# A change to a kernel

A Trainium2 kernel in raw Bass. Each change is traced through the code before it is run; then its result is given, and at the end why.

## The inputs

From the reference program:

~~~python
D_MODEL = 1024
BATCH = 1
SEQ = 1024
DEPTH = 2
DEC_BATCH = 8
DEC_SEQ = 4
PAST_LEN = 2048
PAGE_SIZE = 128
N_A = DEPTH // 2
N_B = DEPTH - N_A
POOL_WINDOWS = (2, 4, 8, 16)
N_POOL_GROUPS = len(POOL_WINDOWS)
W_A = 2 * D_MODEL
GW = W_A // N_POOL_GROUPS
POOL_BUF = max(POOL_WINDOWS) - 1
HEAD_DIM = 64
N_HEADS = D_MODEL // HEAD_DIM
W_B = N_HEADS * HEAD_DIM
Q_BLOCK = 128
EPS = 1e-6
NEG = -1e30
F_BIAS_CENTER = 3.0
kernel_name = 'yoco_pool_forgetting_attention_step'
_drawn_inputs = setup_inputs
def setup_inputs(seed: int = 0) -> dict:
    key = jax.random.key(seed)
    ks = jax.random.split(key, 24)
    f32 = jnp.float32
    n_pages = PAST_LEN // PAGE_SIZE
    n_used = DEC_BATCH * n_pages
    n_phys = n_used + n_used // 4
    nrm = lambda k, s, sc: jax.random.normal(k, s, f32) * sc
    page_table = jax.random.permutation(ks[0], n_phys)[:n_used].reshape(DEC_BATCH, n_pages).astype(jnp.int32)
    kv_w = jnp.concatenate([
        nrm(ks[1], (D_MODEL, 2 * W_B), D_MODEL ** -0.5),
        nrm(ks[2], (D_MODEL, N_HEADS), 0.1 * D_MODEL ** -0.5)], axis=1)
    return {
        'x_prompt': nrm(ks[3], (BATCH, SEQ, D_MODEL), 1.0),
        'x_sample': nrm(ks[4], (DEC_BATCH, DEC_SEQ, D_MODEL), 1.0),
        'state_pool': nrm(ks[5], (N_A, DEC_BATCH, POOL_BUF, W_A), 1.0),
        'cache_k': nrm(ks[6], (n_phys, PAGE_SIZE, N_HEADS, HEAD_DIM), 1.0),
        'cache_v': nrm(ks[7], (n_phys, PAGE_SIZE, N_HEADS, HEAD_DIM), 1.0),
        'cache_logf': jax.nn.log_sigmoid(F_BIAS_CENTER + nrm(ks[8], (n_phys, PAGE_SIZE, N_HEADS), 0.5)),
        'page_table': page_table,
        'c_prompt': nrm(ks[9], (BATCH, D_MODEL), 1.0),
        'c_sample': nrm(ks[10], (DEC_BATCH, D_MODEL), 1.0),
        'ada_w': nrm(ks[11], (DEPTH, D_MODEL, 3 * D_MODEL), 0.5 * D_MODEL ** -0.5),
        'ada_b': nrm(ks[12], (DEPTH, 3 * D_MODEL), 0.02),
        'pre_g': 1.0 + nrm(ks[13], (DEPTH, D_MODEL), 0.05),
        'post_g': 1.0 + nrm(ks[14], (DEPTH, D_MODEL), 0.05),
        'a_in_w': nrm(ks[15], (N_A, D_MODEL, 2 * W_A), D_MODEL ** -0.5),
        'a_grp_w': nrm(ks[16], (N_A, N_POOL_GROUPS, GW, GW), GW ** -0.5),
        'a_scale': 1.0 + nrm(ks[17], (N_A, W_A), 0.1),
        'a_out_w': nrm(ks[18], (N_A, W_A, D_MODEL), W_A ** -0.5),
        'kv_g': 1.0 + nrm(ks[19], (D_MODEL,), 0.05),
        'kv_w': kv_w,
        'f_b': F_BIAS_CENTER + nrm(ks[20], (N_HEADS,), 0.5),
        'b_in_w': nrm(ks[21], (N_B, D_MODEL, 2 * W_B), D_MODEL ** -0.5),
        'b_out_w': nrm(ks[22], (N_B, W_B, D_MODEL), W_B ** -0.5),
    }
def setup_inputs(seed=0):
    import zlib
    import numpy as np
    out = dict(_drawn_inputs(seed))
    spreads = {}
    factors = {'cache_logf': 3.233, 'post_g': 2.787}
    for name, (base, spread) in spreads.items():
        noise = np.random.default_rng([zlib.crc32(name.encode()), seed]).standard_normal(out[name].shape)
        drawn = base * np.exp(spread * noise) if base else spread * noise
        out[name] = __import__('jax').numpy.asarray(drawn.astype(out[name].dtype))
    for name, factor in factors.items():
        out[name] = (out[name] * factor).astype(out[name].dtype)
    return out
~~~

## The kernel

This version passes the check below. Parts that the changes do not touch are left out, as marked.

~~~python
from contextlib import ExitStack
import concourse.bass as bass
from concourse import mybir
ALU = mybir.AluOpType
ACT = mybir.ActivationFunctionType
AX_X = mybir.AxisListType.X
F32 = mybir.dt.float32
F32R = mybir.dt.float32r
I32 = mybir.dt.int32
P = 128
D = 1024
KD = D // P
SEQ = 1024
QB = SEQ // P
NB = 8
NT = 4
NS = NB * NT
T = SEQ + NS
TT = QB + 1
# ... lines 20 to 22 left out
KA = W_A // P
# ... lines 24 to 29 left out
NCOND = 1 + NB
NH = 16
HD = 64
NP = NH // 2
PAGE = 128
NPG = 16
PAST = NPG * PAGE
NR = NH * NT
EPS = 1e-6
NEG = -1e30
BANK = 512
RAW = 2
SPL = 2
# ... lines 43 to 45 left out
QUAD = 32
TOKEN_GROUPS = ((0, 1, 2), (3, 4, 5), (6, 7, 8))
def rows_of(i):
    return P if i < QB else NS
# ... lines 50 to 64 left out
    dve.tensor_tensor(w["lo"][:, 0, 0:kt, :], w["raw"][:, 0, 0:kt, :], w["hi"][:, 0, 0:kt, :].bitcast(F32),
                      ALU.subtract).then_inc(w["split"], 1)
# ... lines 67 to 72 left out
        raw, hi, lo = (w[n][:, j % r, 0:kt, :] for n, r in (("raw", RAW), ("hi", SPL), ("lo", SPL)))
# ... lines 74 to 82 left out
        raw, high, low = (w[n][:, j % r, 0:kt, :] for n, r in (("raw", RAW), ("hi", SPL), ("lo", SPL)))
# ... lines 84 to 89 left out
def product(pe, w, j, kt, acc, act_hi, act_lo, k0, first=True, last=True, moving_ready=None):
    pe.wait_ge(w["split"], j + 1)
    hi, lo = w["hi"], w["lo"]
# ... lines 93 to 95 left out
        for s, (wt, act) in enumerate(((hi, act_hi), (hi, act_lo), (lo, act_hi))):
# ... lines 97 to 104 left out
def build(nc, x_prompt, x_sample, state_pool, cache_k, cache_v, cache_logf, page_table, c_prompt,
# ... lines 106 to 113 left out
    class Arena:
        def __init__(self, at):
            self.at = at
        def take(self, name, shape, dt=F32):
            n = size[dt]
            for d in shape[1:]:
                n *= d
            t = nc.alloc_sbuf_tensor_at(name, shape, dt, offset=self.at)
            self.at = (self.at + n + 31) // 32 * 32
            assert self.at <= top, (name, self.at - top)
            return t
    stage_sems = []
    def sem(name):
        stage_sems.append(nc.alloc_semaphore(name))
        return stage_sems[-1]
# ... lines 129 to 131 left out
    s_xout = [nc.alloc_semaphore(f"s_xout{i}") for i in range(2)]
# ... lines 133 to 138 left out
    gate_d = scratch("gate_d", (2, NCOND, D))
    g_d = scratch("g_d", (KA, P, T))
    x1_d = scratch("x1_d", (TT, P, D))
# ... lines 142 to 144 left out
    og_d = scratch("og_d", (NP, P, T))
# ... lines 146 to 149 left out
    yp = y_prompt.rearrange("a (t p) d -> p (a t) d", p=P)
    ys = y_sample.rearrange("b t d -> (b t) d")
# ... lines 152 to 160 left out
    ident = keep.take("ident", [P, P])
# ... lines 162 to 169 left out
    act_at = keep.at
    actH = keep.take("actH", [P, KA, T], F32R)
    actL_at = keep.at
    actL = keep.take("actL", [P, KA, T], F32R)
    free = keep.at
# ... lines 175 to 178 left out
    ps = ctx.enter_context(nc.psum_tensor("ps", [P, 8, BANK], F32))
# ... lines 180 to 190 left out
    def chainer(name):
        s, n = sem(name), [0]
        def link(eng, ins):
            n[0] += 1
            ins.then_inc(s, 1)
            eng.wait_ge(s, n[0])
        return link
    def b_t(ap):
        return ap[:, :, 1:NCOND].unsqueeze(3).broadcast_to([P, KD, NB, NT])
    class NormedTranspose:
# ... lines 201 to 218 left out
        def pe(self, pe, x_tok, x_ready, x_count, lo=0, hi=None):
            nt, hi = len(self.targets), len(self.rounds) if hi is None else hi
# ... lines 221 to 247 left out
        def pool(self, pool, lo=0, hi=None):
# ... lines 249 to 251 left out
        def dve(self, dve, link, lo=0, hi=None):
            tmp, hi = self.tmp, len(self.rounds) if hi is None else hi
# ... lines 254 to 276 left out
            for k0, A, B in self.targets:
                hi, lo = (x[:, k0:k0 + KD, SEQ:T] for x in (actH, actL))
                v = t.rearrange("p (k b t) -> p k b t", k=KD, b=NB)
                s4 = src.rearrange("p (k b t) -> p k b t", k=KD, b=NB)
                for k in range(KD):
                    if B is not None:
                        bc = A[:, k, 1:NCOND].unsqueeze(2).broadcast_to([P, NB, NT])
                        ins = dve.tensor_tensor(v[:, k], s4[:, k], bc, ALU.mult)
# ... lines 285 to 287 left out
                if B is not None:
                    for k in range(KD):
                        bc = B[:, k, 1:NCOND].unsqueeze(2).broadcast_to([P, NB, NT])
                        ins = dve.tensor_tensor(v[:, k], v[:, k], bc, ALU.add)
# ... lines 292 to 295 left out
    def stage_entry():
# ... lines 297 to 310 left out
        ss = a.take("ss1", [P, TT])
        rstd = a.take("rstd1", [P, TT])
        SLOT = T * 4
# ... lines 314 to 320 left out
        junk = Arena(actL_at + (KD + 2) * SLOT).take("junk1", [P, D])
# ... lines 322 to 350 left out
        s_x = [sem(f"s_x{i}") for i in range(3)]
# ... lines 352 to 355 left out
        s_ss_init, s_ss, s_var, s_std, s_xn = (sem(n) for n in ("s_ss_init", "s_ss", "s_var", "s_std", "s_xn"))
# ... lines 357 to 360 left out
        s_sz, s_g = sem("s_sz"), sem("s_g")
        s_gout = [sem(f"s_gout{i}") for i in range(2)]
        link, plink = chainer("dve_chain1"), chainer("pool_chain1")
# ... lines 364 to 368 left out
        with nc.Block() as block:
            @block.sync
            def _(sp):
# ... lines 372 to 410 left out
            def _(pool):
                pool.memset(ident[:, :], 0.0).then_inc(s_id, 1)
                pool.wait_ge(s_id, 1)
                pool.affine_select(out=ident[:, :], in_=ident[:, :], compare_op=ALU.not_equal, fill=1.0,
                                   base=0, pattern=[[-1, P]], channel_multiplier=1).then_inc(s_const, 1)
                pool.memset(scT[:, :, :], 0.0).then_inc(s_const, 1)
                for t in range(HIST):
                    pool.memset(inv[:, t:t + 1], 1.0 / (t + 1)).then_inc(s_inv, 1)
                split_range(pool, w, jobs, 0, 2)
                normed.pool(pool)
                pool.wait_ge(normed.turned, len(normed.rounds) + 1)
                for i in range(2):
                    pool.memset(U[:, i, 0:HIST], 0.0).then_inc(s_pad, 1)
                    pool.memset(win[:, i, :], 0.0).then_inc(s_pad, 1)
                split_range(pool, w, jobs, 2, len(jobs))
            @block.tensor
            def _(pe):
# ... lines 428 to 515 left out
            def _(act):
# ... lines 517 to 524 left out
                for q, tiles in enumerate(X3):
                    act.wait_ge(s_x[q], 32 if q == 2 else 16)
                    for i in tiles:
# ... lines 528 to 530 left out
                        act.activation(junk[0:r, :], x_tok[0:r, i, :], ACT.Square,
                                       accum_out=ss[0:r, i:i + 1]).then_inc(s_ss, 1)
# ... lines 533 to 592 left out
            def _(dve):
                def add_bias(n):
                    r = n * (KD + 1) + KD
                    row = ada[r % 3][:, 0:BANK]
# ... lines 597 to 599 left out
                def modulation(n, l):
# ... lines 601 to 605 left out
                    for q in range(2):
                        k = slice(4 * q, 4 * q + 4)
                        ins = dve.scalar_tensor_tensor(
# ... lines 609 to 635 left out
                for n, (kind, gr, i) in enumerate(kinds):
                    j = gr * GT + i
                    u = U[:, j % 2]
                    if kind == "u":
# ... lines 640 to 647 left out
                        while step < size_w:
                            lo = 2 * step - 1
# ... lines 650 to 707 left out
    class GroupTranspose:
# ... lines 709 to 776 left out
        def dve_sample(self, dve, link):
# ... lines 778 to 785 left out
            for k0, A, B in self.targets:
                hi, lo = (x[:, k0:k0 + KD, SEQ:T] for x in (actH, actL))
                for k in range(KD):
                    if B is not None:
                        bc = A[:, k, 1:NCOND].unsqueeze(2).broadcast_to([P, NB, NT])
                        ins = dve.tensor_tensor(v[:, k], s4[:, k], bc, ALU.mult)
# ... lines 792 to 794 left out
                if B is not None:
                    for k in range(KD):
                        bc = B[:, k, 1:NCOND].unsqueeze(2).broadcast_to([P, NB, NT])
                        ins = dve.tensor_tensor(v[:, k], v[:, k], bc, ALU.add)
# ... lines 799 to 801 left out
    def stage_token_out(layer, mat, nk, load, x_src, targets):
# ... lines 803 to 805 left out
        mov = Arena(a.at).take(f"mov_{tag}", [P, 4, T])
        y = a.take(f"y_{tag}", [P, 3, D])
        x_in = a.take(f"x_in_{tag}", [P, 3, D])
        G = a.take(f"G_{tag}", [P, 2, D])
        postg_at = a.at
        postg = a.take(f"postg_{tag}", [P, D])
        junk = Arena(postg_at).take(f"junk_{tag}", [P, D])
        tmp = a.take(f"tmp_{tag}", [P, 4, 3 * P])
        ss = a.take(f"ss_{tag}", [P, 2, TT])
        rstd = a.take(f"rstd_{tag}", [P, 2, TT])
        jobs = [mat[k * P:(k + 1) * P, :].rearrange("p (a n) -> p a n", a=KD) for g in TOKEN_GROUPS for k in range(nk)]
        s_in = [sem(f"s_in_{tag}{i}") for i in range(4)]
        s_high, s_low = sem(f"s_high_{tag}"), sem(f"s_low_{tag}")
        s_g, s_gs, s_G, s_init = (sem(f"{n}_{tag}") for n in ("s_gin", "s_gsin", "s_G", "s_init"))
        s_x = [sem(f"s_x{i}_{tag}") for i in range(3)]
        s_y, s_ya, s_yd = (sem(f"{n}_{tag}") for n in ("s_y", "s_ya", "s_yd"))
        s_ss, s_ss2, s_var, s_std = (sem(f"{n}_{tag}") for n in ("s_ss", "s_ss2", "s_var", "s_std"))
        s_scaled, s_new, s_xn, s_out = sem(f"s_scaled_{tag}"), sem(f"s_new_{tag}"), sem(f"s_xn_{tag}"), s_xout[layer]
        link = chainer(f"dve_chain_{tag}")
        normed = GroupTranspose(tag, targets, tmp) if targets else None
        each = 2 if targets else 1
        with nc.Block() as block:
            @block.sync
            def _(sp):
                for g, tiles in enumerate(TOKEN_GROUPS):
                    for k in range(nk):
                        stream_weight(sp, w, g * nk + k, jobs[g * nk + k])
                        if g == 0:
                            if k >= 4:
                                sp.wait_ge(s_low, k - 3)
                            sp.dma_start(mov[:, k % 4], load[k]).then_inc(s_in[k % 4], 16)
                        if g == 0 and k == 4:
                            sp.dma_start(G[:, 0, :], gate_d[layer, 0:1, :].broadcast_to([P, D])).then_inc(s_g, 16)
                            sp.dma_start(postg[:, :], post_g[layer:layer + 1, :].broadcast_to([P, D])).then_inc(s_g, 16)
                            for b in range(NB):
                                sp.dma_start(G[b * NT:(b + 1) * NT, 1, :],
                                             gate_d[layer, 1 + b:2 + b, :].broadcast_to([NT, D])).then_inc(s_gs, 16)
                        if k == nk - (1 if g == 0 else 2):
                            if g == 0:
                                sp.wait_ge(s_low, nk)
                            elif normed:
                                sp.wait_ge(normed.turned, g * KD)
                            else:
                                sp.wait_ge(s_new, 3 * g)
                            for i, t in enumerate(tiles):
                                sp.dma_start(x_in[0:rows_of(t), i, :], x_src(t)).then_inc(s_x[i], 16)
            @block.gpsimd
            def _(pool):
                split_weights(pool, w, jobs)
                if normed:
                    normed.pool(pool, len(TOKEN_GROUPS) - 1)
            @block.tensor
            def _(pe):
                for g, tiles in enumerate(TOKEN_GROUPS):
                    for k in range(nk):
                        j = g * nk + k
                        pe.wait_ge(w["split"], j + 1)
                        if g == 0:
                            pe.wait_ge(s_low, k + 1)
                        hi, lo = (w[n][:, j % SPL].rearrange("p a n -> p (a n)") for n in ("hi", "lo"))
                        for i, t in enumerate(tiles):
                            n, at = 3 * g + i, slice(t * P, t * P + rows_of(t))
                            if k == 0 and n >= 4:
                                pe.wait_ge(s_ya, n - 3)
                                pe.wait_ge(s_yd, n - 3)
                                if normed and i == 0 and g >= 2:
                                    pe.wait_ge(normed.full, len(targets) * KD * (g - 1))
                            for s, (act, wt) in enumerate(((actH, hi), (actH, lo), (actL, hi))):
                                for c in range(2):
                                    mm = pe.matmul(ps[0:rows_of(t), 2 * (n % 4) + c, :], act[:, k, at],
                                                   wt[:, c * BANK:(c + 1) * BANK],
                                                   start=k == 0 and s == 0, stop=k == nk - 1 and s == 2)
                            if i < 2 and k == nk - 1:
                                mm.then_inc(s_y, 1)
                        mm.then_inc(w["used"], 1)
                        if normed and g and 5 <= k < 5 + KD:
                            normed.pe(pe, g - 1, k - 5, x_in, s_xn)
                if normed:
                    g = len(TOKEN_GROUPS) - 1
                    for k in range(KD):
                        normed.pe(pe, g, k, x_in, s_xn)
                    normed.pe_sample(pe, x_in)
# ... lines 888 to 893 left out
            def _(act):
# ... lines 895 to 900 left out
                for g, tiles in enumerate(TOKEN_GROUPS):
# ... lines 902 to 907 left out
                    for i, t in enumerate(tiles):
# ... lines 909 to 914 left out
                        act.activation(junk[0:r, :], y[0:r, i, :], ACT.Square,
                                       accum_out=ss[0:r, 0, t:t + 1]).then_inc(s_ss, 1)
# ... lines 917 to 919 left out
                    for i, t in enumerate(tiles):
                        r, n = rows_of(t), 3 * g + i
                        act.wait_ge(s_new, n + 1)
                        if normed:
# ... lines 924 to 926 left out
                            act.activation(junk[0:r, :], y[0:r, i, :], ACT.Square,
                                           accum_out=ss[0:r, 1, t:t + 1]).then_inc(s_ss2, 1)
# ... lines 929 to 936 left out
            def _(dve):
# ... lines 938 to 980 left out
    def stage_projections():
# ... lines 982 to 1006 left out
        link, alink = chainer("dve_chain4"), chainer("act_chain4")
# ... lines 1008 to 1020 left out
        with nc.Block() as block:
            @block.sync
            def _(sp):
                with nc.allow_non_contiguous_dma(reason="one value a head"):
                    sp.dma_start(fb[:, :], f_b.rearrange("(h a) -> h a", a=1)).then_inc(s_fb, 16)
                sp.dma_start(pt[:, :], page_table.rearrange("(a b) g -> a (b g)", a=1)).then_inc(s_pt, 16)
                sp.wait_ge(s_pt, 16)
                reg = sp.alloc_register("page4")
                for j, src in enumerate(jobs):
                    stream_weight(sp, w, j, src)
                    for t in range(4 * j, min(4 * j + 4, NB * NPG)):
                        sp.reg_load(reg, pt[0:1, t:t + 1])
                        page = bass.ds(sp.snap(reg, min_val=0, max_val=n_phys - 1), 1)
                        sp.dma_start(LF[:, t % NPG, t // NPG * NH:(t // NPG + 1) * NH],
                                     cache_logf[page].rearrange("a k h -> (a k) h")).then_inc(s_lfc, 16)
                sp.wait_ge(s_lfc, 16 * NB * NPG)
            @block.gpsimd
            def _(pool):
                split_weights(pool, w, jobs)
            @block.tensor
            def _(pe):
                late = None
                for n, x in enumerate(kinds):
                    if n >= 2:
                        was = kinds[n - 2]
                        if was[0] == "f":
                            pe.wait_ge(s_fx, 1)
                        else:
                            pe.wait_ge(s_o, order[was] + 1)
                    product(pe, w, n, KD, acc[n % 2], actH, actL, 0 if x[0] in "kvf" else KD)
                    if late:
                        pe.wait_ge(s_o, order[late] + 1)
                        rows.pe(pe, turn[late], o[:, order[late] % 2])
                    late = x if x[0] in "kv" else None
                pe.wait_ge(s_lf, 1)
                pe.wait_ge(s_F, 1)
                pe.wait_ge(s_o, len(tiles))
                for i in range(TT):
                    r = rows_of(i)
                    mm = pe.transpose(ps[0:r, 0, i * NH:(i + 1) * NH], lfT[:, i * P:i * P + r], ident[0:NH, 0:NH])
                for i in range(QB):
                    mm = pe.transpose(ps[:, 0, (TT + i) * NH:(TT + i + 1) * NH], F[:, i * P:(i + 1) * P],
                                      ident[0:NH, 0:NH])
                mm.then_inc(s_lT, 1)
            @block.scalar
            def _(act):
                split_first_high(act, w, jobs[0])
                late = None
                for n, x in enumerate(kinds):
                    if x[0] == "f":
                        act.wait_ge(s_fx, 1)
                        alink(act, act.activation(fe[:, :], fx[:, :], ACT.Abs))
                        alink(act, act.activation(fe[:, :], fe[:, :], ACT.Exp, scale=-1.0))
                        act.activation(fe[:, :], fe[:, :], ACT.Ln, bias=1.0).then_inc(s_fe, 1)
                        continue
                    m = order[x]
                    act.wait_ge(w["used"], n + 1)
                    if outs_before[x]:
                        act.wait_ge(s_oout[m % 2], 16 * outs_before[x])
                    if m >= 2 and tiles[m - 2][0] in "kv":
                        act.wait_ge(rows.turned, 3 * (turn[tiles[m - 2]] + 1))
                    dst, src = as_thirds(o[:, m % 2]), thirds(acc[n % 2])
                    if x[0] == "z":
                        act.activation(dst, src, ACT.Silu).then_inc(s_o, 1)
                    elif x[0] == "q":
                        act.activation(dst, src, ACT.Copy, scale=HD ** -0.5).then_inc(s_o, 1)
                    else:
                        act.copy(dst, src).then_inc(s_o, 1)
                    if late:
                        store_rows(act, late)
                    late = x if x[0] in "kv" else None
                    if x[0] in store:
                        act.wait_ge(s_o, m + 1)
                        act.dma_start(store[x[0]][x[1]], o[:, m % 2]).then_inc(s_oout[m % 2], 16)
                act.wait_ge(s_F, 1)
                act.wait_ge(s_lrow, 1)
                act.dma_start(negF_d, fe[:, 0:SEQ]).then_inc(s_lout, 16)
                act.dma_start(lfp, lrow[:, 0:QB, :]).then_inc(s_lout, 16)
                act.dma_start(lfs, lrow[0:NS, QB, :]).then_inc(s_lout, 16)
                act.wait_ge(s_lout, 48)
                for i in range(2):
                    act.wait_ge(s_oout[i], 16 * count[i])
                    act.wait_ge(s_tout[i], 32 * NP)
            @block.vector
            def _(dve):
                split_first_low(dve, w, jobs[0])
                dve.memset(F[:, :], 1.0).then_inc(s_ones, 1)
                for n, x in enumerate(kinds):
                    if x[0] == "f":
                        dve.wait_ge(w["used"], n + 1)
                        dve.wait_ge(s_fb, 16)
                        dve.tensor_scalar(as_thirds(fx[:, :]), acc[n % 2][0:NH, :, 0:CH], fb[:, 0:1], None,
                                          ALU.add).then_inc(s_fx, 1)
                        dve.wait_ge(s_fe, 1)
                        dve.wait_ge(s_fx, 1)
                        link(dve, dve.tensor_scalar(fx[:, :], fx[:, :], 0.0, None, ALU.min))
                        dve.tensor_tensor(lfT[:, :], fx[:, :], fe[:, :], ALU.subtract).then_inc(s_lf, 1)
                        dve.wait_ge(s_lf, 1)
                        dve.wait_ge(s_ones, 1)
                        link(dve, dve.tensor_tensor_scan(fx[:, 0:SEQ], F[:, :], lfT[:, 0:SEQ], 0.0,
                                                         op0=ALU.mult, op1=ALU.add))
                        link(dve, dve.tensor_scalar(fe[:, 0:SEQ], fx[:, 0:SEQ], -1.0, None, ALU.mult))
                        dve.tensor_copy(F[:, :], fx[:, 0:SEQ]).then_inc(s_F, 1)
                    elif x[0] in "kv":
                        t = turn[x]
                        if t >= 2:
                            dve.wait_ge(s_tout[t % 2], 32 * (t // 2))
                        rows.dve(dve, t, tk[:, t % 2])
                dve.wait_ge(s_lT, 1)
                link(dve, dve.tensor_copy(lrow[:, 0:QB, :], ps[:, 0, 0:QB * NH].rearrange("p (i h) -> p i h", h=NH)))
                link(dve, dve.tensor_copy(lf_s[:, :], ps[0:NS, 0, QB * NH:TT * NH]))
                link(dve, dve.tensor_copy(Ftok[:, :, :], ps[:, 0, TT * NH:(TT + QB) * NH].rearrange(
                    "p (i h) -> p i h", h=NH)))
                dve.tensor_copy(lrow[0:NS, QB, :], lf_s[:, :]).then_inc(s_lrow, 1)
    def stage_attention():
        a = Arena(act_at)
        HG, QUAD = 4, 32
# ... lines 1138 to 1164 left out
        B = a.take("B", [P, 2, PAST + NS])
# ... lines 1166 to 1175 left out
        X = b.take("X", [NS, NB, NH])
# ... lines 1177 to 1181 left out
        LT, G = B[:, 0, 0:PAST + NT], B[:, 1, :]
# ... lines 1183 to 1198 left out
        def row(R, u):
# ... lines 1200 to 1222 left out
        s_lT5, s_LT, s_X, s_newf, s_G, s_Gd = (sem(n) for n in ("s_lT5", "s_LT", "s_X", "s_newf", "s_G", "s_Gd"))
# ... lines 1224 to 1232 left out
        link, plink = chainer("dve_chain5"), chainer("pool_chain5")
# ... lines 1234 to 1245 left out
        with nc.Block() as block:
            @block.sync
            def _(sp):
                def query_load(p, what):
# ... lines 1250 to 1253 left out
                    sp.dma_start(dst[:, i], src[p, :, 0:SEQ]).then_inc(s_qk[i], 16)
                def forget_load(p, h):
# ... lines 1256 to 1258 left out
                    sp.dma_start(nF[:, i, h], negF_d[2 * p + h:2 * p + h + 1, :].broadcast_to([P, SEQ])).then_inc(
                        s_nF[i], 16)
                def gate_load(p):
# ... lines 1262 to 1264 left out
                    sp.dma_start(zT[:, i], zT_d[p, :, 0:SEQ]).then_inc(s_z[i], 16)
# ... lines 1266 to 1270 left out
                sp.dma_start(q_s[:, :, :], qT_d[:, :, SEQ:T].rearrange("k p n -> p k n")).then_inc(s_set, 16)
                sp.dma_start(k_s[:, :, :], kT_d[:, :, SEQ:T].rearrange("k p n -> p k n")).then_inc(s_set, 16)
                sp.dma_start(z_s[:, :, :], zT_d[:, :, SEQ:T].rearrange("k p n -> p k n")).then_inc(s_set, 16)
# ... lines 1274 to 1278 left out
                def bias_load(bq):
# ... lines 1280 to 1283 left out
                    for q in range(HG):
                        at = bq * NH + q * NH // HG
                        sp.dma_start(B[q * QUAD:q * QUAD + NR // HG, bq % 2, :],
                                     G_d[at:at + NH // HG, :].unsqueeze(1).broadcast_to([NH // HG, NT, PAST + NS])).then_inc(
# ... lines 1288 to 1318 left out
            def _(pool):
# ... lines 1320 to 1329 left out
                pool.affine_select(out=v, in_=v, compare_op=ALU.is_ge, fill=0.0, base=NT - 1,
                                   pattern=[[NT, NB], [0, NH]], channel_multiplier=-1).then_inc(s_c, 1)
# ... lines 1332 to 1336 left out
                pool.affine_select(out=v, in_=v, compare_op=ALU.is_ge, fill=0.0, base=-(NS - NT),
                                   pattern=[[0, P // NT], [1, n]], channel_multiplier=0).then_inc(s_c, 1)
# ... lines 1339 to 1344 left out
                def reciprocals(R, u):
# ... lines 1346 to 1348 left out
                    for h in range(2):
                        pool.tensor_scalar(diag[:, R % 2, u, h, :], ident[:, :], rinv[:, R % 2, u, h:h + 1], None,
                                           ALU.mult).then_inc(s_diag, 1)
# ... lines 1352 to 1363 left out
            def _(pe):
# ... lines 1365 to 1370 left out
                def scores(R, c):
                    i, b0, w, _ = chunk(R, c)
# ... lines 1373 to 1391 left out
                def values(R, c):
                    i, b0, w, _ = chunk(R, c)
# ... lines 1394 to 1452 left out
                def side(s, what, r, part):
# ... lines 1454 to 1468 left out
                    else:
                        pe.wait_ge(s_dexp, r + 1)
                        for g in range(KG):
                            at = (KG * part + g) * P
                            mm = pe.transpose(ps[:, 6, g * P:(g + 1) * P], Sd[:, r % 2, at:at + P], ident[:, :])
# ... lines 1474 to 1504 left out
            @block.scalar
            def _(act):
                act.wait_ge(s_lT5, 1)
                act.wait_ge(s_c, 1)
                act.copy(LT[:, 0:PAST].rearrange("p (b n) -> p b n", b=4), ps[:, 0:4, :]).then_inc(s_LT, 1)
                act.wait_ge(s_newf, 1)
                act.copy(LT[:, PAST:PAST + NT], ps[:, 4, 0:NT]).then_inc(s_LT, 1)
                act.wait_ge(s_G, 1)
                act.dma_start(G_d, G[:, :]).then_inc(s_Gd, 16)
                def exps(R, u, h):
                    t = Sb[:, R % 2, h, row(R, u)]
                    act.wait_ge(s_max, 2 * R + u + 1)
                    act.activation(t, t, ACT.Exp, bias=nmax[:, R % 2, u, h:h + 1],
                                   accum_out=rsum[:, R % 2, u, h:h + 1]).then_inc(s_exp, 1)
                def probs_out(R, c, h):
# ... lines 1520 to 1523 left out
                    act.copy(PT[:, n % 2, h, 0:w * P], ps[:, 2, 0:w * P]).then_inc(s_PTe, 1)
                for u, h in ((LONG, 0), (LONG, 1), (SHORT, 0), (SHORT, 1)):
                    exps(0, u, h)
                for s in range(STEPS):
                    R, k = s // 4, s % 4
                    r, work = s // UN - 1, side_work(s)
                    if s < PAGES:
# ... lines 1531 to 1533 left out
                        act.copy(KT[:, s // KG % 2, 0:4, s % KG * P:(s % KG + 1) * P],
# ... lines 1535 to 1537 left out
                    if work and work[0] == "probs":
                        act.wait_ge(s_side, sides_before[s] + 1)
                        h = KG * work[2]
                        act.copy(PTd[:, h:h + KG, :, :],
                                 ps[:, 6, :].rearrange("p (g q r) -> p g q r", g=KG, q=HG)).then_inc(s_side_read, 1)
                    if work and work[0] == "new":
                        act.wait_ge(s_side, sides_before[s] + 1)
                        act.copy(PTn[:, :], ps[0:NS, 6, 0:P]).then_inc(s_side_read, 1)
# ... lines 1546 to 1561 left out
                    if 0 <= r < NB and s % UN == 2:
                        st = dstat[:, r % 2]
                        act.wait_ge(s_dmax, r + 1)
                        act.activation(Sd[:, r % 2, :], Sd[:, r % 2, :], ACT.Exp, bias=st[:, 0:1],
                                       accum_out=st[:, 1:2]).then_inc(s_dexp, 1)
                    if 0 <= r < NP and s % UN == 2:
                        act.wait_ge(s_gate, 4 * (r + 1))
                        act.dma_start(og_d[r, :, 0:SEQ], ogp[:, r % 2]).then_inc(s_ogd[r % 2], 16)
                act.wait_ge(s_side_read, sides_before[STEPS])
                act.dma_start(og_d[:, :, SEQ:T].rearrange("k p n -> p k n"), ogs[:, :, :]).then_inc(s_ogd[0], 16)
                act.wait_ge(s_ogd[0], 16 * (NP // 2 + 1))
                act.wait_ge(s_ogd[1], 16 * (NP // 2))
            @block.vector
            def _(dve):
                dve.wait_ge(s_c, 1)
                dve.tensor_tensor(X[:, :, :], bm[:, :, :], lf_s[:, :].unsqueeze(1).broadcast_to([NS, NB, NH]),
                                  ALU.mult).then_inc(s_X, 1)
                dve.tensor_reduce(tsel[:, :], ident[0:NS, 0:NS].rearrange("p (b t) -> p t b", t=NT), AX_X,
                                  ALU.add).then_inc(s_X, 1)
                def logits(R, c):
# ... lines 1582 to 1588 left out
                    for h in range(2):
                        dve.scalar_tensor_tensor(out=Sb[:, R % 2, h, at:at + w * P],
                                                 in0=nF[:, p % 2, h, b0 * P:(b0 + w) * P],
                                                 scalar=Ftok[:, i, 2 * p + h:2 * p + h + 1], in1=ps[:, h, 0:w * P],
                                                 op0=ALU.add, op1=ALU.add).then_inc(s_bias, 1)
                def row_max(R, u):
                    dve.wait_ge(s_mask, 2 * R + u + 1)
                    dve.tensor_reduce(nmax[:, R % 2, u, :], Sb[:, R % 2, :, row(R, u)], AX_X, ALU.max,
                                      negate=True).then_inc(s_max, 1)
                def invert(R, u):
                    dve.wait_ge(s_exp, 4 * R + 2 * u + 2)
                    dve.reciprocal(rinv[:, R % 2, u, :], rsum[:, R % 2, u, :]).then_inc(s_rinv, 1)
                def gate(R):
# ... lines 1602 to 1608 left out
                    at = slice(i, QB - i, QB - 1 - 2 * i)
                    og, z = (x[:, p % 2].rearrange("p (i n) -> p i n", n=P)[:, at, :] for x in (ogp, zT))
                    o, inv = (ps[:, 5, x * P:(x + 2) * P].rearrange("p (i n) -> p i n", n=P) for x in (0, 2))
                    link(dve, dve.tensor_tensor(z, inv, z, ALU.mult))
                    dve.tensor_tensor(og, o, z, ALU.mult).then_inc(s_gate, 1)
                def page_rows(j):
# ... lines 1615 to 1620 left out
                    at = slice(KG * g * P, KG * (g + 1) * P)
                    dve.tensor_tensor(Sd[:, bq % 2, at], ps[:, 3, :], B[:, bq % 2, at], ALU.add).then_inc(s_rowe, 1)
                    dve.wait_ge(s_rowe, j + 1)
                    link(dve, dve.tensor_reduce(pmax[:, bq % 2, g:g + 1], Sd[:, bq % 2, at], AX_X, ALU.max))
                def new_rows(bq):
                    new = slice(PAST, PAST + NS)
                    dve.tensor_tensor(Sd[:, bq % 2, new], ps[:, 6, 0:NS], B[:, bq % 2, new], ALU.add).then_inc(s_side_read, 1)
                    dve.wait_ge(s_side_read, sides_before[UN * (bq + 1)] + 1)
                    link(dve, dve.tensor_tensor(Sd[:, bq % 2, new], Sd[:, bq % 2, new],
                                                nmask[:, NS - NT - NT * bq:2 * NS - NT - NT * bq], ALU.add))
                    link(dve, dve.tensor_reduce(pmax[:, bq % 2, NGR:NGR + 1], Sd[:, bq % 2, new], AX_X, ALU.max))
                dve.wait_ge(s_LT, 2)
                n = PAST + NT
                link(dve, dve.tensor_tensor_scan(LT[:, :], one[:, 0:1].broadcast_to([P, n]), LT[:, :], 0.0,
                                                 op0=ALU.mult, op1=ALU.add))
                dve.tensor_scalar(G[:, 0:PAST], LT[:, 0:PAST], LT[:, n - 1:n], -1.0, ALU.subtract, ALU.mult)
                dve.tensor_scalar(G[:, PAST:PAST + NS].rearrange("p (b t) -> p b t", b=NB),
                                  LT[:, PAST:n].unsqueeze(1).broadcast_to([P, NB, NT]), LT[:, n - 1:n], -1.0,
                                  ALU.subtract, ALU.mult).then_inc(s_G, 1)
# ... lines 1640 to 1646 left out
                for h in range(2):
                    for c in range(2):
                        r, at = slice(h * HD, (h + 1) * HD), (2 * c + h) * NT
                        dve.tensor_copy(qblk[r, c::2, :, at:at + NT],
                                        q_s[r, c::2, :].rearrange("p k (b t) -> p k b t", t=NT)).then_inc(s_qst, 1)
                dve.wait_ge(s_c, 2)
                link(dve, dve.tensor_reduce(nmask[:, :], mpre[:, :, :].rearrange("p h c -> p c h"), AX_X, ALU.add))
                link(dve, dve.tensor_scalar(nmask[:, :], nmask[:, :], 1.0, -NEG, ALU.subtract, ALU.mult))
                invert(0, LONG)
                for s in range(STEPS):
# ... lines 1657 to 1664 left out
                    if R < RN and k == 0:
                        invert(R, SHORT)
                        if R + 1 < RN:
                            row_max(R + 1, LONG)
                    if work:
                        what, n, part = work
                        if what == "score":
                            dve.wait_ge(s_side, sides_before[s] + 1)
                            new_rows(n)
                        elif what == "sample":
                            dve.wait_ge(s_side, sides_before[s] + 1)
                            o4 = ps[:, 6, 0:GC].rearrange("p (c q i t) -> p c q i t", c=2, q=HG, t=NT)
                            for c in range(2):
                                for h in range(2):
                                    rows, at = slice(h * HD, (h + 1) * HD), slice(n * NT, (n + 1) * NT)
                                    ins = dve.tensor_tensor(ogs[rows, c::2, at], o4[rows, c, :, 2 * c + h, :],
                                                            z_s[rows, c::2, at], ALU.mult)
                            ins.then_inc(s_side_read, 1)
                    if R + 1 < RN and k == 1:
                        logits(R + 1, 2)
                    if R + 2 < RN and k >= 2:
                        logits(R + 2, k - 2)
                    if s > KG and s % KG == 1 and s <= PAGES + 1:
                        page_rows(s // KG - 1)
                    if k == 0 and 0 < R <= RN:
                        gate(R - 1)
                    if R + 1 < RN and k == 2:
                        row_max(R + 1, SHORT)
                    if R + 1 < RN and k == 3:
                        invert(R + 1, LONG)
                    if 0 <= r < NB and s % UN == 1:
                        dve.tensor_reduce(dstat[:, r % 2, 0:1], pmax[:, r % 2, 0:NGR + 1], AX_X, ALU.max,
                                          negate=True).then_inc(s_dmax, 1)
# ... lines 1698 to 1703 stand in the diff
                    [(0, kvg, None), (KD, modA[:, 1], modB[:, 1])])
    end_stage()
    stage_projections()
# ... lines 1707 to 1713 stand in the diff
        "kv_w", "f_b", "b_in_w", "b_out_w"]
_OUTS = [(1, SEQ, D), (NB, NT, D), (1, 1, HIST, W_A), (1, NB, HIST, W_A), (1, SEQ, NH, HD), (1, SEQ, NH, HD),
         (1, SEQ, NH), (NB, NT, NH, HD), (NB, NT, NH, HD), (NB, NT, NH)]
def kernel(**inputs):
    import numpy as _np
    import concourse.bacc as _bacc
    from concourse import mybir as _mybir
    from concourse.bass_utils import run_bass_kernel_spmd as _run
    nc = _bacc.Bacc("TRN2", target_bir_lowering=False, num_devices=1)
    arrays, args = {}, []
    for name in _INS:
        a = _np.ascontiguousarray(inputs[name])
        arrays[f"in_{name}_dram"] = a
        args.append(nc.dram_tensor(f"in_{name}_dram", a.shape, _mybir.dt.from_np(a.dtype), kind="ExternalInput").ap())
    for i, shape in enumerate(_OUTS):
        args.append(nc.dram_tensor(f"out_{i}_dram", shape, _mybir.dt.float32, kind="ExternalOutput").ap())
    build(nc, *args)
    r = _run(nc, [arrays], core_ids=[0])
    return tuple(r.results[0][f"out_{i}_dram"] for i in range(len(_OUTS)))
~~~

## The check

Each version is built for the chip and then run in the instruction-level simulator with its race detector on. The run must end, and the outputs must be finite and agree with the reference within bounds. A version can fail by a data race, a semaphore race, a deadlock, NaN or inf, wrong values, a read of memory that it has not written, or a refusal by the build. The simulator fills memory that was never written with NaN and refuses most reads of bytes that still belong to an earlier tile.

## Change 1, to the kernel above

~~~diff
--- before.py
+++ after.py
@@ -1698,6 +1698,172 @@
                     if 0 <= r < NB and s % UN == 3:
                         dve.wait_ge(s_dexp, r + 1)
                         dve.reciprocal(dstat[:, r % 2, 2:3], dstat[:, r % 2, 1:2]).then_inc(s_dinv, 1)
+    def stage_last():
+        a = Arena(free)
+        raw_at = a.at
+        raw = a.take("raw_l", [P, KD, D])
+        part = Arena(raw_at).take("part_l", [P, 2, BANK])
+        samp = a.take("samp_l", [P, KD, NS])
+        G = a.take("G_l", [P, 2, D])
+        sel = a.take("sel_l", [P, NS])
+        ss = a.take("ss_l", [P, TT])
+        rstd = a.take("rstd_l", [P, TT])
+        postg = Arena(a.at).take("postg_l", [P, D])
+        junk = a.take("junk_l", [P, D])
+        mov = Arena(a.at).take("mov_l", [P, 4, T])
+        y = a.take("y_l", [P, 3, D])
+        x_in = a.take("x_in_l", [P, 3, D])
+        half = KD * T * 4
+        hi = Arena(act_at + half).take("w_hi_l", [P, KD, D], F32R)
+        lo = Arena(actL_at + half).take("w_lo_l", [P, KD, D], F32R)
+        ORDER = (0, 1, 2, 3, 4, 5, 6, QB, 7)
+        FIRST = 3
+        PAIR = {t: t % 4 for t in range(7)}
+        PAIR[QB], PAIR[7] = 0, 1
+        PART = 3
+        s_raw, s_samp = [sem(f"s_raw{k}") for k in range(KD)], sem("s_samp")
+        s_mov = [sem(f"s_mov{i}") for i in range(4)]
+        s_x = [sem(f"s_lx{i}") for i in range(3)]
+        s_store = [sem(f"s_store{i}") for i in range(3)]
+        s_wh0, s_wh, s_split, s_high, s_low = sem("s_wh0"), sem("s_wh"), sem("s_wsplit"), sem("s_mhigh"), sem("s_mlow")
+        s_g, s_gs, s_G, s_init = sem("s_lg"), sem("s_lgs"), sem("s_lG"), sem("s_linit")
+        s_y, s_py, s_pa, s_pd = sem("s_ly"), sem("s_py"), sem("s_pa"), sem("s_pd")
+        s_ss, s_var, s_std, s_scaled, s_new = (sem(n) for n in ("s_lss", "s_lvar", "s_lstd", "s_lscaled", "s_lnew"))
+        link = chainer("dve_chain_l")
+        with nc.Block() as block:
+            @block.sync
+            def _(sp):
+                for k in range(KD):
+                    sp.dma_start(raw[:, k, :], b_out_w[0][k * P:(k + 1) * P, :]).then_inc(s_raw[k], 16)
+                    if k >= 4:
+                        sp.wait_ge(s_low, k - 3)
+                    sp.dma_start(mov[:, k % 4], og_d[k]).then_inc(s_mov[k % 4], 16)
+                sp.dma_start(samp[:, :, :], og_d[:, :, SEQ:T].rearrange("k p n -> p k n")).then_inc(s_samp, 16)
+                sp.dma_start(G[:, 0, :], gate_d[1, 0:1, :].broadcast_to([P, D])).then_inc(s_g, 16)
+                sp.dma_start(postg[:, :], post_g[1:2, :].broadcast_to([P, D])).then_inc(s_g, 16)
+                for b in range(NB):
+                    sp.dma_start(G[b * NT:(b + 1) * NT, 1, :], gate_d[1, 1 + b:2 + b, :].broadcast_to([NT, D])).then_inc(s_gs, 16)
+                sp.wait_ge(s_low, KD)
+                for m in range(3):
+                    sp.dma_start(x_in[:, m, :], x1_d[ORDER[m]]).then_inc(s_x[m], 16)
+                for m, t in enumerate(ORDER):
+                    r = rows_of(t)
+                    sp.wait_ge(s_new, m + 1)
+                    sp.dma_start(yp[:, t, :] if t < QB else ys, y[0:r, m % 3, :]).then_inc(s_store[m % 3], 16)
+                    if m + 3 < TT:
+                        u = ORDER[m + 3]
+                        sp.dma_start(x_in[0:rows_of(u), m % 3, :], x1_d[u, 0:rows_of(u)]).then_inc(s_x[m % 3], 16)
+                for i in range(3):
+                    sp.wait_ge(s_store[i], 16 * 3)
+            @block.gpsimd
+            def _(pool):
+                for k in range(1, KD):
+                    pool.wait_ge(s_raw[k], 16)
+                    pool.tensor_copy(hi[:, k, :], raw[:, k, :]).then_inc(s_wh, 1)
+                    pool.wait_ge(s_wh, k)
+                    if k == 1:
+                        pool.wait_ge(s_split, 1)
+                    pool.tensor_tensor(lo[:, k, :], raw[:, k, :], hi[:, k, :].bitcast(F32),
+                                       ALU.subtract).then_inc(s_split, 1)
+            @block.tensor
+            def _(pe):
+                def passes(t, k):
+                    r, at = rows_of(t), slice(t * P, t * P + rows_of(t))
+                    for s, (act, wt) in enumerate(((actH, hi), (actH, lo), (actL, hi))):
+                        for c in range(2):
+                            mm = pe.matmul(ps[0:r, 2 * PAIR[t] + c, :], act[:, k, at], wt[:, k, c * BANK:(c + 1) * BANK],
+                                           start=k == 0 and s == 0, stop=k == KD - 1 and s == 2)
+                    return mm
+                def sample_strips():
+                    pe.wait_ge(s_samp, 16)
+                    for i in range(KD // 4):
+                        for c in range(2):
+                            for q in range(4):
+                                k = 4 * i + q
+                                mm = pe.matmul(ps[q * QUAD:(q + 1) * QUAD, 2 * PART + c, :], samp[:, k, :],
+                                               raw[:, k, c * BANK:(c + 1) * BANK], start=i == 0, stop=i == KD // 4 - 1)
+                    return mm
+                def sample_sum():
+                    pe.wait_ge(s_pa, 1)
+                    pe.wait_ge(s_pd, 1)
+                    for c in range(2):
+                        mm = pe.matmul(ps[0:NS, 2 * PAIR[QB] + c, :], sel[:, :], part[:, c, :], start=True, stop=True)
+                    return mm
+                for k in range(KD):
+                    pe.wait_ge(s_split, k + 1)
+                    pe.wait_ge(s_low, k + 1)
+                    for t in range(FIRST):
+                        mm = passes(t, k)
+                        if k == KD - 1:
+                            mm.then_inc(s_y, 1)
+                for t in range(FIRST, 7):
+                    if t >= 4:
+                        pe.wait_ge(s_scaled, t - 3)
+                    for k in range(KD):
+                        mm = passes(t, k)
+                    mm.then_inc(s_y, 1)
+                pe.wait_ge(s_scaled, 4)
+                sample_strips().then_inc(s_py, 1)
+                pe.wait_ge(s_scaled, 6)
+                for k in range(KD):
+                    mm = passes(7, k)
+                    if k == 1:
+                        sample_sum().then_inc(s_y, 1)
+                mm.then_inc(s_y, 1)
+            @block.scalar
+            def _(act):
+                act.wait_ge(s_raw[0], 16)
+                act.copy(hi[:, 0, :], raw[:, 0, :]).then_inc(s_wh0, 1)
+                for k in range(KD):
+                    act.wait_ge(s_mov[k % 4], 16 * (k // 4 + 1))
+                    act.copy(actH[:, k, :], mov[:, k % 4]).then_inc(s_high, 1)
+                act.wait_ge(s_init, 1)
+                act.wait_ge(s_G, 1)
+                for m, t in enumerate(ORDER):
+                    r = rows_of(t)
+                    if t == QB:
+                        act.wait_ge(s_py, 1)
+                        act.copy(part[:, 0, :], ps[:, 2 * PART, :]).then_inc(s_pa, 1)
+                    act.wait_ge(s_y, m + 1)
+                    if m:
+                        act.wait_ge(s_ss, m)
+                    act.activation(junk[0:r, :].rearrange("p (c n) -> p c n", c=2), ps[0:r, 2 * PAIR[t]:2 * PAIR[t] + 2, :],
+                                   ACT.Square, accum_out=ss[0:r, m:m + 1]).then_inc(s_ss, 1)
+                    act.wait_ge(s_var, m + 1)
+                    act.activation(rstd[:, m:m + 1], rstd[:, m:m + 1], ACT.Sqrt).then_inc(s_std, 1)
+            @block.vector
+            def _(dve):
+                dve.wait_ge(s_wh0, 1)
+                dve.tensor_tensor(lo[:, 0, :], raw[:, 0, :], hi[:, 0, :].bitcast(F32), ALU.subtract).then_inc(s_split, 1)
+                for k in range(KD):
+                    dve.wait_ge(s_high, k + 1)
+                    dve.tensor_tensor(actL[:, k, :], mov[:, k % 4], actH[:, k, :].bitcast(F32),
+                                      ALU.subtract).then_inc(s_low, 1)
+                dve.memset(ss[:, :], 1.0).then_inc(s_init, 1)
+                link(dve, dve.tensor_reduce(sel[:, :], ident[:, :].rearrange("p (q j) -> p j q", q=4), AX_X, ALU.add))
+                dve.wait_ge(s_g, 32)
+                dve.wait_ge(s_gs, 16 * NB)
+                link(dve, dve.tensor_tensor(G[:, 0], G[:, 0], postg[:, :], ALU.mult))
+                dve.tensor_tensor(G[0:NS, 1], G[0:NS, 1], postg[0:NS, :], ALU.mult).then_inc(s_G, 1)
+                dve.wait_ge(s_G, 1)
+                for m, t in enumerate(ORDER):
+                    r, v = rows_of(t), rstd[:, m:m + 1]
+                    if t == QB:
+                        dve.wait_ge(s_py, 1)
+                        dve.tensor_copy(part[:, 1, :], ps[:, 2 * PART + 1, :]).then_inc(s_pd, 1)
+                    dve.wait_ge(s_ss, m + 1)
+                    dve.tensor_scalar(v, ss[:, m:m + 1], 1.0 / D, EPS, ALU.mult, ALU.add).then_inc(s_var, 1)
+                    dve.wait_ge(s_std, m + 1)
+                    link(dve, dve.reciprocal(v, v))
+                    if m >= 3:
+                        dve.wait_ge(s_store[m % 3], 16 * (m // 3))
+                    row = y[0:r, m % 3, :].rearrange("p (c n) -> p c n", c=2)
+                    dve.scalar_tensor_tensor(out=row, in0=ps[0:r, 2 * PAIR[t]:2 * PAIR[t] + 2, :], scalar=v[0:r],
+                                             in1=G[0:r, t // QB, :].rearrange("p (c n) -> p c n", c=2),
+                                             op0=ALU.mult, op1=ALU.mult).then_inc(s_scaled, 1)
+                    dve.wait_ge(s_scaled, m + 1)
+                    dve.wait_ge(s_x[m % 3], 16 * (m // 3 + 1))
+                    dve.tensor_tensor(y[0:r, m % 3, :], y[0:r, m % 3, :], x_in[0:r, m % 3, :], ALU.add).then_inc(s_new, 1)
     stage_entry()
     end_stage()
     stage_token_out(0, a_out_w[0], 2 * KD, g_d, lambda t: x_p[:, t, :] if t < QB else x_s,
@@ -1707,7 +1873,7 @@
     end_stage()
     stage_attention()
     end_stage()
-    stage_token_out(1, b_out_w[0], KD, og_d, lambda t: x1_d[t, 0:rows_of(t)], None)
+    stage_last()
     ctx.close()
 _INS = ["x_prompt", "x_sample", "state_pool", "cache_k", "cache_v", "cache_logf", "page_table", "c_prompt",
         "c_sample", "ada_w", "ada_b", "pre_g", "post_g", "a_in_w", "a_grp_w", "a_scale", "a_out_w", "kv_g",
~~~

### Trace

1. Hunks.
- Hunk 1 adds `stage_last()`. New SBUF names are `raw`, `part` (over `raw`), `samp`, `G`, `sel`, `ss`, `rstd`, `postg`/`junk` (shared), `mov` under `y` and `x_in`, and `hi`/`lo` in the upper halves of `actH`/`actL`. It uses PSUM pairs 0 to 3, a new tile order and 37 semaphores plus a chain.
- Hunk 2 replaces the second `stage_token_out` call with `stage_last()`.

2. Addresses. T = 1056, so a slot is 4224 bytes and `half` is 33792. `hi` takes 8·1024·4 = 32768 bytes from `act_at + half` and ends at 66560, below 16·4224 = 67584. `lo` does the same in `actL`. The passes use `act[:, k]` with k < 8, bytes below 33792. Neither overlaps a used slot.

3. Space. From `free`: 32768 + 1024 + 8192 + 128 + 64 + 64 + 4096 + 24576 = 70912. The old stage took 43200 printed bytes (`y`, `x_in`, `G`, `postg`, `tmp`, two statistics), plus six 4096-byte weight slots if its weight buffers start at `free`, about 67776. Growth is about 3 KiB. The two activation tensors add 135168, giving 206080 plus `keep`. `top` and most of `keep` are left out. Against about 208 KiB, `keep` may hold about 6,700 bytes; the printed names of that kind (ident 512, Ftok 512, modulation tables) are small. It probably fits, though the total cannot be formed.

4. Loading. At k = 4 `sp.wait_ge(s_low, k - 3)` asks for 1, the subtraction that read `mov[0]`; at k = 7 it asks for 4. That subtraction waited for `s_high`, so the scalar read is finished too. The scalar wait is `16 * (k // 4 + 1)`: 16 for k = 0, 32 for k = 4. The second transfer on a slot is issued only after the first was consumed, so its increments cannot be mixed. Can the start deadlock? `s_low` 1 needs `s_wh0`, which needs `s_raw[0]`; both transfers were issued before. No cycle.

5. Weight split. `s_split` has two incrementing engines. Vector gives the first; Pool at k = 1 does `pool.wait_ge(s_split, 1)` before its own. Values 2 to 8 are Pool's in sequence, so `pe.wait_ge(s_split, k + 1)` is met by one set only. Pool reads `hi[:, k]` after `s_wh` reaches k, the k-th copy. `hi[:, 0]` comes from Scalar and is read by Vector after `s_wh0`; PE inherits this order.

6. Main products. In the first loop t = 0, 1, 2 use banks 0-1, 2-3, 4-5, with start only at k = 0, s = 0, so interleaved groups lie in separate banks. t = 3 uses banks 6-7, fresh in this stage. t = 4 waits `s_scaled` 1 and reuses pair 0 of tile 0; t = 6 waits 3 and reuses pair 2 of tile 2. `s_scaled` m+1 follows both the Square (`s_ss`) and the scaling read. Reuse is ordered.

7. Sample strips. `samp` is read after `s_samp` 16. `raw` is all loaded, since `s_split` 8 covers every `s_raw`. Output is pair 3, banks 6 and 7; `s_scaled` 4 frees tile 3. Could four starts in one bank clear one another? For q = 0..3 the outputs are partitions 0-31, 32-63, 64-95, 96-127, and the Trainium skill's PSUM page makes the zero region bank × quadrants written, groups in different quadrants being independent. At i = 1 each adds onto its own i = 0 product. K is 128 for all, so there is one row tile; different column tiles may share a bank. Strip q sums k = q and k = q+4, covering all eight k.

8. `part` over `raw`. It is 2·512·4 = 4096 bytes, exactly `raw[:, 0, :]`. Readers of those bytes are the Scalar copy, Vector's `lo` and the strips. Writes wait for `s_py`, placed on the last strip matmul; matmuls complete in program order, and PE had passed `s_split` 1. Pool reads only k ≥ 1. Scalar reads bank 6 and Vector bank 7, so there is no collision. All 128 partitions of both banks were written, as NS = 32 fills each quadrant.

9. Sum. `sel[p, j]` is the sum over q of `ident[p, 32q + j]`, one where p mod 32 = j. Its transpose times `part` adds the four strips. `sel` was finished by the `link` wait before any `s_scaled`. `s_pa` and `s_pd` cover both halves. The target is pair 0, last used by tile 4 at m = 4; `s_scaled` 6 covers it, and tile 5's pair 1 for tile 7.

10. Is the order at the end a deadlock? After strips PE needs `s_scaled` 6, from m = 5, whose `s_y` 6 is already due. PE then waits in k = 1 of tile 7 for `s_pa`/`s_pd`. Scalar and Vector get there after m = 6, needing only `s_y` 7, issued before strips. Sample sum gives `s_y` 8, m = 7; tile 7 gives 9, m = 8. Order agrees with `ORDER`.

11. Statistics. `ss` is memset to 1.0 and Scalar waits `s_init`, so for the 32-row tile the other rows hold 1.0 when all 128 are read. `rstd` passes Vector, Scalar, Vector through `s_var` and `s_std`, then `link`. Column m is used once. Consecutive tiles use different pairs (2, 0, 1 at the end), so Scalar's next Square does not meet Vector's scaling in a bank.

12. Overlays. `junk` is written after `s_G`, whose instruction follows the linked multiplication of `G[:, 0]`, so both reads of `postg` are finished. `x_in` lies at 12288-24576 above the start of `mov` (16896 bytes); its transfers wait `s_low` KD = 8. `y` is first written after `s_ss` 1, which follows PE's final `s_low` wait. At m = 3 the wait is `s_store[0]` 16, at m = 8 `s_store[2]` 32. `x_in` slot m%3 is refilled after `s_new` m+1; `s_x` thresholds are 16, 32, 48. The end waits 48 per slot, three stores each.

13. Operands. The scaling takes one PSUM tensor and one SBUF tensor; fp32 writes only. Pool has no PSUM operand. `G[:, 1]` is read on 32 rows only, the rows loaded. `x1_d[8]` is read on 32 rows; the others are full tiles.

14. Unseen order: is `x1_d` complete? Its stores use `s_xout[0]`, and the waits on it are left out. The old sync code also read `x1_d` with no printed wait, so the ordering lies in lines not shown; if it sat inside the removed second call, it would be lost. Nothing printed decides this. The `og_d` stores are waited by Scalar with 16·5 and 16·4 before the stage ends.

15. Weighing. No printed line gives a certain fault. The remaining risks are the unseen `s_xout[0]` wait, then the SBUF limit. The riskiest new access is the write of `part` over `raw[:, 0]`, closed by `act.wait_ge(s_py, 1)` and `dve.wait_ge(s_py, 1)`. The forecast is a pass.

Verdict before the run: it passes the check (chance of passing: 77 in 100).

### Result

The version passed the check. It also gave the right result on a Trainium2 chip.

## Why change 1 passed

A near version failed with a semaphore race:

~~~text
SemaphoreRace: Pool (I-22306) increments semaphore 126:s_wh from 1 to 2 and is not ordered after DVE (I-22833)'s wait for it >= 1, which can be met by Activation (I-22765) (incremented it to 1) and also by this update: on hardware the wait may pass after either.
~~~

From that version to this one:

~~~diff
--- before.py
+++ after.py
@@ -1726,5 +1726,5 @@
         s_x = [sem(f"s_lx{i}") for i in range(3)]
         s_store = [sem(f"s_store{i}") for i in range(3)]
-        s_wh, s_split, s_high, s_low = sem("s_wh"), sem("s_wsplit"), sem("s_mhigh"), sem("s_mlow")
+        s_wh0, s_wh, s_split, s_high, s_low = sem("s_wh0"), sem("s_wh"), sem("s_wsplit"), sem("s_mhigh"), sem("s_mlow")
         s_g, s_gs, s_G, s_init = sem("s_lg"), sem("s_lgs"), sem("s_lG"), sem("s_linit")
         s_y, s_py, s_pa, s_pd = sem("s_ly"), sem("s_py"), sem("s_pa"), sem("s_pd")
@@ -1761,5 +1761,5 @@
                     pool.wait_ge(s_raw[k], 16)
                     pool.tensor_copy(hi[:, k, :], raw[:, k, :]).then_inc(s_wh, 1)
-                    pool.wait_ge(s_wh, k + 1)
+                    pool.wait_ge(s_wh, k)
                     if k == 1:
                         pool.wait_ge(s_split, 1)
@@ -1814,5 +1814,5 @@
             def _(act):
                 act.wait_ge(s_raw[0], 16)
-                act.copy(hi[:, 0, :], raw[:, 0, :]).then_inc(s_wh, 1)
+                act.copy(hi[:, 0, :], raw[:, 0, :]).then_inc(s_wh0, 1)
                 for k in range(KD):
                     act.wait_ge(s_mov[k % 4], 16 * (k // 4 + 1))
@@ -1834,5 +1834,5 @@
             @block.vector
             def _(dve):
-                dve.wait_ge(s_wh, 1)
+                dve.wait_ge(s_wh0, 1)
                 dve.tensor_tensor(lo[:, 0, :], raw[:, 0, :], hi[:, 0, :].bitcast(F32), ALU.subtract).then_inc(s_split, 1)
                 for k in range(KD):
~~~

The easiest place to break is the first slice of the weight split, because two engines make `hi`: Scalar writes `hi[:, 0]`, Pool writes `hi[:, 1]` to `hi[:, 7]`, and Vector subtracts `hi[:, 0]`.

Here Scalar's copy alone increments `s_wh0`, and `dve.wait_ge(s_wh0, 1)` can be met by nothing else. Pool's copies alone increment `s_wh`, and `pool.wait_ge(s_wh, k)` counts exactly k of them.

The near version put both engines on `s_wh`. Its message names Pool's step from 1 to 2, unordered after Vector's wait for 1, which Activation's increment can also meet. Nothing orders Pool's copy of slice 1 against Scalar's copy of slice 0. If Pool came first, Vector could read `hi[:, 0]` before it is written (that outcome was not run). The deciding rule follows from the message: an increment that a `wait_ge` does not count, and that could meet it in place of one that it counts, must be ordered after that wait or after the increments that it counts.

`s_split` still has two incrementing engines. `if k == 1: pool.wait_ge(s_split, 1)` puts Vector's first, so each value has one source.

`part` over `raw[:, 0]` is kept right by the `s_py` waits on Scalar and Vector.

The trace in hindsight. The forecast was right. Step 5 decided it: it found one source for each value of `s_split`, Pool alone on `s_wh`, and `hi[:, 0]` read after `s_wh0`. It did not spell out that sharing `s_wh` would race. Recounted: 70912 bytes for the stage, 206080 with the activation tensors, about 6,700 left, and 37 semaphores besides the chain all hold.

Step 3 rested on the unseen `top` and `keep`, and guessed that `Ftok` and the modulation tables sit in `keep`. Step 14 rested on unseen waits for `s_xout[0]`. The build settles that the stage fits. The run, with its race detector on, reported no unordered read of `x1_d`, so that doubt closes for the checker; the correct output on the chip agrees.

To carry over. When a change divides one producer loop between two engines, check every wait on the shared semaphore for which increments can meet it; where a wait does not count them all, give each engine its own semaphore, or make the second engine wait for the first's increment before adding its own.
